# A change to a kernel

A Trainium2 kernel in Tile for eight cores. Each change is traced through the code before it is run; then its result is given, and at the end why.

## The inputs

From the reference program:

~~~python
D_MODEL = 1024
BATCH = 1
SEQ = 256
DEPTH = 2
GRID_W = 64
CTX_LEN = 256
RMS_EPS = 1e-6
N_MOD = 9
D_FF = 2816
POOL_WINDOWS = (2, 4, 8, 16)
POOL_GROUPS = len(POOL_WINDOWS)
POOL_DIM = D_MODEL // 2
POOL_GROUP_DIM = POOL_DIM // POOL_GROUPS
MLA_HEADS = D_MODEL // 128
QK_NOPE_DIM = 64
QK_ROPE_DIM = 32
QK_HEAD_DIM = QK_NOPE_DIM + QK_ROPE_DIM
V_HEAD_DIM = 64
Q_LORA_RANK = 768
KV_LORA_RANK = 256
ROPE_AXIS_DIM = QK_ROPE_DIM // 2
ROPE_THETA = 10000.0
ATTN_SCALE = 1.0 / math.sqrt(QK_HEAD_DIM)
QBLOCK = 128
AB_IN_DIM = POOL_DIM + Q_LORA_RANK + KV_LORA_RANK + QK_ROPE_DIM
AB_OUT_DIM = POOL_DIM + MLA_HEADS * V_HEAD_DIM
CONV_DIM = D_MODEL
CONV_WIDTH = 3
N_EVEN = (DEPTH + 1) // 2
N_ODD = DEPTH // 2
kernel_name = 'hybrid_pool_mla_shortconv_dit_block'
_drawn_inputs = setup_float32
def setup_float32(seed: int = 0) -> dict:
    key = jax.random.key(0)
    ks = jax.random.split(key, 24)
    def nrm(k, shape, scale):
        return jax.random.normal(k, shape, jnp.float32) * scale
    D, F = D_MODEL, D_FF
    return {
        'x': nrm(ks[0], (BATCH, SEQ, D), 1.0),
        'c': nrm(ks[1], (BATCH, D), 1.0),
        'ctx': nrm(ks[2], (BATCH, CTX_LEN, D), 1.0),
        'c_ctx': nrm(ks[3], (D,), 1.0),
        'norm_g': 1.0 + nrm(ks[4], (DEPTH, 3, D), 0.02),
        'w_mod': nrm(ks[5], (DEPTH, D, N_MOD * D), 0.5 * D ** -0.5),
        'b_mod': nrm(ks[6], (DEPTH, N_MOD * D), 0.02),
        'ffn_w_gate': nrm(ks[7], (DEPTH, 2, D, F), D ** -0.5),
        'ffn_w_up': nrm(ks[8], (DEPTH, 2, D, F), D ** -0.5),
        'ffn_w_down': nrm(ks[9], (DEPTH, 2, F, D), F ** -0.5),
        'ab_w_in': nrm(ks[10], (N_EVEN, D, AB_IN_DIM), D ** -0.5),
        'pool_w': nrm(ks[11], (N_EVEN, POOL_GROUPS, POOL_GROUP_DIM, POOL_GROUP_DIM), POOL_GROUP_DIM ** -0.5),
        'pool_scale': 1.0 + nrm(ks[12], (N_EVEN, POOL_DIM), 0.1),
        'q_norm_g': 1.0 + nrm(ks[13], (N_EVEN, Q_LORA_RANK), 0.02),
        'w_uq': nrm(ks[14], (N_EVEN, Q_LORA_RANK, MLA_HEADS * QK_HEAD_DIM), Q_LORA_RANK ** -0.5),
        'kv_norm_g': 1.0 + nrm(ks[15], (N_EVEN, KV_LORA_RANK), 0.02),
        'w_ukv': nrm(ks[16], (N_EVEN, KV_LORA_RANK, MLA_HEADS * (QK_NOPE_DIM + V_HEAD_DIM)), KV_LORA_RANK ** -0.5),
        'ab_w_out': nrm(ks[17], (N_EVEN, AB_OUT_DIM, D), AB_OUT_DIM ** -0.5),
        'conv_w_in': nrm(ks[18], (N_ODD, D, 3 * CONV_DIM), D ** -0.5),
        'conv_w': nrm(ks[19], (N_ODD, CONV_WIDTH, CONV_DIM), CONV_WIDTH ** -0.5),
        'conv_w_out': nrm(ks[20], (N_ODD, CONV_DIM, D), CONV_DIM ** -0.5),
        'final_norm_g': 1.0 + nrm(ks[21], (D,), 0.02),
    }
def setup_float32(seed=0):
    import zlib
    import numpy as np
    out = dict(_drawn_inputs(seed))
    spreads = {}
    factors = {'ctx': 4.654,
     'norm_g': 3.898,
     'q_norm_g': 8.0,
     'w_uq': 2.669,
     'kv_norm_g': 8.0,
     'final_norm_g': 2.765}
    for name, (base, spread) in spreads.items():
        noise = np.random.default_rng([zlib.crc32(name.encode()), seed]).standard_normal(out[name].shape)
        drawn = base * np.exp(spread * noise) if base else spread * noise
        out[name] = __import__('jax').numpy.asarray(drawn.astype(out[name].dtype))
    for name, factor in factors.items():
        out[name] = (out[name] * factor).astype(out[name].dtype)
    return out
def setup_inputs():
    return {k: jnp.asarray(v).astype(jnp.bfloat16) for k, v in setup_float32(0).items()}
~~~

## The kernel

This version passes the check below. Parts that the changes do not touch are left out, as marked.

~~~python
import math
import numpy as np
import ml_dtypes
from concourse import mybir
import concourse.bass as bass
BF = mybir.dt.bfloat16
FH = mybir.dt.float16
F32 = mybir.dt.float32
I32 = mybir.dt.int32
AF = mybir.ActivationFunctionType
ALU = mybir.AluOpType
AX = mybir.AxisListType
GROUPS = [list(range(8))]
ALL = ("core_a", "core_b", "hbm")
EPS = 1e-6
SCALE = 1.0 / math.sqrt(96.0)
FB = 2
W1, W2, WM = 16, 8, 12
T = 16
def input_shard_spec():
    return {
        "x": (None, ALL, None),
# ... lines 23 to 36 left out
def _perm():
    return np.array([32 * R + 16 * h + t for h in range(2) for R in range(8) for t in range(T)])
def _rope():
    tok = np.arange(256)
    f = np.power(np.float32(10000.0), -np.arange(0, 16, 2, dtype=np.float32) / np.float32(16))
    ar = (tok // 64)[:, None].astype(np.float32) * f
    ac = (tok % 64)[:, None].astype(np.float32) * f
    cos = np.concatenate([np.cos(ar), np.cos(ar), np.cos(ac), np.cos(ac)], 1)
    sin = np.concatenate([np.sin(ar), np.sin(ar), np.sin(ac), np.sin(ac)], 1)
    return cos.astype(np.float32), sin.astype(np.float32)
# ... lines 47 to 59 left out
def kernel(tc, ins, outs):
    E = mybir.EngineType
    with tc.manual_schedule(engines={E.PE, E.DVE, E.Activation, E.Pool, E.SP}):
        _body(tc, ins, outs)
def _body(tc, ins, outs):
    nc = tc.nc
    out = outs[0]
    P = 128
# ... lines 68 to 71 left out
    two = np.tile(np.eye(32), (2, 2))
    sel_d = nc.inline_tensor(np.concatenate([np.tile(np.eye(T), (8, 1)), np.concatenate([two, 0 * two], 0)], 1).astype(bf), name="c_sel")
# ... lines 74 to 78 left out
    with tc.sbuf_pool(name="sb", bufs=1) as sb, tc.psum_pool(name="ps", bufs=1) as pp:
        V, A, TE, G = nc.vector, nc.scalar, nc.tensor, nc.gpsimd
        def tile(shape, dt, name):
            return sb.tile(list(shape), dt, name=name)
        def rot(shape, dt, name, bufs=2):
            return sb.tile(list(shape), dt, name=name, tag=name, bufs=bufs)
        def ptile(shape, dt, tag):
            return pp.tile(list(shape), dt, name="ps_" + tag, tag=tag, bufs=2 if tag in "gu" else 1)
        def after(dma, ins_):
            tc.add_manual_dep(dma.ins, ins_.ins.name, mybir.DependencyInfo(mybir.DependencyClass.Sync, mybir.DependencyReason.DATA), reason="pace")
        shared = []
        def rtile(shape, dt, name):
            t = tile(shape, dt, name)
            shared.append(t)
            return t
        NMOD = (32, 64, 24, 24, 24, 24)
        r_mod = [rtile([P, 8, n], F32, f"r_mod{i}") for i, n in enumerate(NMOD)]
        NU, NR = 14, 14
# ... lines 97 to 117 left out
        A.dma_start(out=cc2[:, 1:2], in_=ins["c_ctx"][:].rearrange("(p o) -> p o", o=1))
# ... lines 119 to 122 left out
        def load_mod(w, l, k, c0, c1, step=1024):
            for c in range(c0, c1, step):
                nc.sync.dma_start(out=w[:, c:c + step], in_=ins["w_mod"][l, :, k * 3072 + c:k * 3072 + c + step])
        ident = tile([P, P], BF, "ident")
        A.activation(out=junk[:, 1:2], in_=junk[:, 0:1], func=AF.Silu)
        A.dma_start(out=ident[:], in_=ident_d[:, :])
# ... lines 129 to 134 left out
        A.activation(out=scf[:], in_=cc2[:], func=AF.Silu)
# ... lines 136 to 197 left out
        with tc.collective(replica_groups=GROUPS, shared_outs=[t[:] for t in shared], sems=nsem) as cc:
            sems = iter(cc.sems)
            def gather(dst, src, pattern, **sizes):
                s = next(sems)
                inc = cc.remote_dma_broadcast_einops(dst, src, remote_sem=s, repeat=pattern, sizes=sizes)
                cc.wait_inc(s, inc, acquire=[dst])
            def scatter(dst, src, pattern, **sizes):
                s = next(sems)
                inc = cc.remote_dma_broadcast_einops(dst, src, remote_sem=s, rearrange=pattern, sizes=sizes)
                cc.wait_inc(s, inc, acquire=[dst])
            iu, ip = iter(r_u), iter(r_p)
            FC = ((0, 128), (1, 128), (2, 96))
            t3 = lambda ap: ap.rearrange("p (r t) -> p r t", t=T)
            def bc8(ap, n=T):
                return ap.unsqueeze(2).to_broadcast([P, 8, n])
# ... lines 213 to 217 left out
            def mod_mm(idx, w, at, cols, j0, j1, tag="u", defer=False):
                n = (j1 - j0) * cols
                pm = ptile([P, 2 * n], F32, tag)
                for j in range(j0, j1):
                    o = 2 * cols * (j - j0)
                    TE.matmul(pm[:, o:o + 2 * cols], w[:, j * P:(j + 1) * P], scv[:, 0:2 * cols], start=True, stop=True)
                f = lambda: V.tensor_reduce(out=msend[idx][:, at // 2:at // 2 + n], in_=pm[:].rearrange("p (n w) -> p n w", w=2), axis=AX.X, op=ALU.add)
                return f if defer else f()
            def mod_send(idx):
                gather(r_mod[idx][:], msend[idx][:], "R p f -> S p R f")
            def mod_sum(idx):
                md = tile([P, NMOD[idx]], F32, f"modsum{idx}")
                V.tensor_reduce(out=md[:], in_=r_mod[idx][:].rearrange("p r f -> p f r"), axis=AX.X, op=ALU.add)
                return md
            bT, last = {}, {}
            SH, GS, GT = {}, {}, {}
            def ss_coef(key, l, k, m):
                mb = tile([P, 16], F32, "mb" + "%d%d%s" % key)
                V.tensor_tensor(out=mb[:], in0=m, in1=bT[l][:, k * 24:k * 24 + 16], op=ALU.add)
                gs = tile([P, 8], F32, "gs" + "%d%d%s" % key)
                V.scalar_tensor_tensor(out=gs[:], in0=mb[:, 8:16], scalar=1.0, in1=ng(l, k), op0=ALU.add, op1=ALU.mult)
                GS[key], SH[key] = gs[:], mb[:, 0:8]
            def gate_coef(key, l, k, m, mul):
                g2 = tile([P, 8], F32, "gt" + "%d%d%s" % key)
                V.tensor_tensor(out=g2[:], in0=m, in1=bT[l][:, k * 24 + 16:k * 24 + 24], op=ALU.add)
                if mul != 1.0:
                    V.tensor_scalar(out=g2[:], in0=g2[:], scalar1=mul, scalar2=None, op0=ALU.mult)
                GT[key] = g2[:]
# ... lines 246 to 260 left out
            def square(h):
                sq = rot([P, 8, T], BF, "sq", 4)
                V.tensor_tensor(out=sq[:], in0=h[:], in1=h[:], op=ALU.mult)
                return sq
            def mean_sq(sq):
                pms = ptile([P, T], F32, "st")
                TE.matmul(pms[:], epsl[:, 0:P], epsl[:, P:P + T], start=True, stop=False)
                for c in range(8):
                    TE.matmul(pms[:], ones[:], sq[:, c, :], start=False, stop=(c == 7))
                return pms
            def mean_sq2(sq):
                pms = ptile([P, 2 * T], F32, "st")
                TE.matmul(pms[:], epsl[:, 0:P], epsl[:, P:P + 2 * T], start=True, stop=False)
                for c in range(8):
                    TE.matmul(pms[:], ones[:], sq[:, c, :, :].rearrange("p a t -> p (a t)"), start=False, stop=(c == 7))
                return pms[:, 0:T], pms[:, T:2 * T]
            def stats(h):
                return mean_sq(square(h))
            def rs_b(rs):
                return rs[:].unsqueeze(1).to_broadcast([P, 8, T])
            def scaled(h, key):
                hg = rot([P, 8, T], F32, "hn", 4)
                V.tensor_tensor(out=hg[:], in0=h[:], in1=bc8(GS[key]), op=ALU.mult)
                return hg
            def norm_tail(*jobs, mid=None):
                normed(*((hg[:], hg, pms) for hg, pms, key in jobs), mid=mid)
                us = rot([P, len(jobs), 8, T], FH, "us%d" % len(jobs), 4 if len(jobs) == 1 else 1)
                for i, (hg, pms, key) in enumerate(jobs):
                    V.tensor_tensor(out=us[:, i], in0=hg[:], in1=bc8(SH[key]), op=ALU.add)
                last["own"] = us
                out = [send_u(us[:, i]) for i in range(len(jobs))]
                return out if len(jobs) > 1 else out[0]
            def norm_own(hg, pms, key, out):
                normed((hg[:], hg, pms))
                V.tensor_tensor(out=out, in0=hg[:], in1=bc8(SH[key]), op=ALU.add)
# ... lines 296 to 310 left out
            def send_u(us):
                d = next(iu)
                gather(d[:].rearrange("p r c t -> p r (c t)"), us.rearrange("p c t -> p (c t)"), "R p f -> S p R f")
                return d
            def sum_up(d):
                y = ptile([P, 8, T], F32, "y")
                for c in range(8):
                    TE.matmul(y[:, c, :], d[c // 4][:, (c % 4) * P:(c % 4 + 1) * P], sel[:, 0:T], start=True, stop=True)
                return y
            def update(h, d, gkey, y=None):
                y = sum_up(d) if y is None else y
                tmp = rot([P, 8, T], F32, "tmp")
                i = V.tensor_tensor(out=tmp[:], in0=y[:], in1=bc8(GT[gkey]), op=ALU.mult)
                V.tensor_tensor(out=h[:], in0=h[:], in1=tmp[:], op=ALU.add)
                return i
            def down(pairs, n, tag="o"):
                po = ptile([P, 512], F32, "o%d" % n if tag == "o" else tag)
                for i, (a, b) in enumerate(pairs):
                    TE.matmul(po[:], a, b[:, n * 512:(n + 1) * 512], start=(i == 0), stop=(i == len(pairs) - 1))
                return po
            def push(po, n, d, eng):
                pt = rot([P, 512], FH, "part%d" % n)
                i = (A.copy if eng is A else V.tensor_copy)(out=pt[:], in_=po[:])
                scatter(d[n][:], pt[:], "R (S t) f -> S (R t) f", t=T)
                last["push"] = i
            class Half:
                def __init__(self, u, w, tag="y"):
                    self.tag = tag
                    self.u, (self.wg, self.wu, self.wd) = u, w
                    self.sg = rot([P, 3, P], F32, "sg")
                    self.hh = rot([P, 3, P], FH, "hh")
                def mm(self, ps, w, ch, m):
                    for k in range(8):
                        TE.matmul(t3(ps), w[:, k, ch * P:ch * P + m], self.u[:, :, k, :], start=(k == 0), stop=(k == 7))
                def g(self, a=0, b=3):
                    if a == 0:
                        self.pg = ptile([P, 3, P], F32, "g")
                    for ch, m in FC[a:b]:
                        self.mm(self.pg[0:m, ch, :], self.wg, ch, m)
                    if b == 3:
                        A.activation(out=self.sg[:, 0:2, :], in_=self.pg[:, 0:2, :], func=AF.Silu)
                        A.activation(out=self.sg[0:96, 2, :], in_=self.pg[0:96, 2, :], func=AF.Silu)
                def up(self):
                    self.up_mm(0)
                    self.up_mm(1)
                    self.up_hh()
                    self.up_mm(2)
                def up_mm(self, ch):
                    if ch == 0:
                        self.pu = ptile([P, 2, P], F32, "u")
                    if ch < 2:
                        self.mm(self.pu[:, ch, :], self.wu, ch, P)
                        return
                    pv = ptile([96, P], F32, self.tag)
                    self.mm(pv[:], self.wu, 2, 96)
                    V.scalar_tensor_tensor(out=self.hh[0:96, 2, :], in0=pv[:], scalar=1.0 / 16, in1=self.sg[0:96, 2, :],
                                           op0=ALU.mult, op1=ALU.mult)
                def up_hh(self):
                    V.scalar_tensor_tensor(out=self.hh[:, 0:2, :], in0=self.pu[:], scalar=1.0 / 16, in1=self.sg[:, 0:2, :],
                                           op0=ALU.mult, op1=ALU.mult)
                def down(self, d):
                    for n in range(2):
                        push(down([(self.hh[0:m, ch, :], self.wd[0:m, ch, :]) for ch, m in FC], n), n, d, A)
                def down_both(self, d):
                    po = [ptile([P, 512], F32, "o%d" % n) for n in range(2)]
                    for n, ch in ((0, 0), (0, 1), (1, 0), (0, 2), (1, 1), (1, 2)):
                        m = FC[ch][1]
                        TE.matmul(po[n][:], self.hh[0:m, ch, :], self.wd[0:m, ch, n * 512:(n + 1) * 512], start=(ch == 0), stop=(ch == 2))
                        if ch == 2:
                            push(po[n], n, d, A)
            def warm(n, tag="g", w=P):
                d = ptile([P, 512], F32, tag)
                for _ in range(n):
                    TE.matmul(d[:, 0:w], ones[:], warmer[:, 0:w], start=True, stop=True)
# ... lines 385 to 402 left out
            def mod0(j0, j1):
                for j in range(j0, j1):
                    TE.matmul(pm[:].rearrange("p a b c -> p (a b c)")[:, 4 * j:4 * j + 4], wm0[0][:, j * P:(j + 1) * P], scv[:, 0:4], start=True, stop=True)
# ... lines 406 to 427 left out
            def sum0(s, si):
                V.tensor_reduce(out=m0[s][:], in_=r_mod[0][:].rearrange("p r (f a) -> p a f r", a=2)[:, si], axis=AX.X, op=ALU.add)
# ... lines 430 to 447 left out
            H = {n: Half(u0[n], w_a0, "o1") for n, s in order}
# ... lines 449 to 470 left out
            def coefs1(s, si):
                gate_coef((0, 0, s), 0, 0, m1v[:, 0:8, si], 8.0)
                ss_coef((0, 1, s), 0, 1, m1v[:, 8:24, si])
# ... lines 474 to 516 left out
            class KV:
                def __init__(self, i):
                    self.i, self.n = i, 2 * T
                    self.pz = ptile([P, 4, 2 * T], F32, "g")
                def z(self, u):
                    a, b = ((0, 64), (32, 96))[self.i]
                    rows = (slice(0, 64), slice(64, 128))[self.i]
                    for c in range(2):
                        for k in range(8):
                            TE.matmul(t3(self.pz[:, c, :]), w_kv[:, k, c * P:(c + 1) * P], u[:, :, k, :], start=(k == 0), stop=(k == 7))
                    for k in range(8):
                        TE.matmul(t3(self.pz[rows, 2, :]), wkr[:, k, a:b], u[:, :, k, :], start=(k == 0), stop=(k == 7))
                def zev(self):
                    n = self.n
                    self.sq = tile([P, 2, n], BF, f"kvsq{self.i}")
                    A.activation(out=self.sq[:], in_=self.pz[:, 0:2, :], func=AF.Square)
                    self.hz = tile([P, 2, n], F32, f"kvhz{self.i}")
                    self.last = A.copy(out=self.hz[:], in_=self.pz[:, 0:2, :])
                    if self.i == 0:
                        self.kt = tile([64, n], FH, "kvkt")
                        V.tensor_tensor(out=self.kt[:], in0=self.pz[0:64, 2, :], in1=ktab[:], op=ALU.mult)
                    else:
                        A.copy(out=snd[self.i][64:128, 2, :], in_=self.pz[64:128, 2, :])
                def ss(self, tag):
                    n = self.n
                    self.ps = ptile([P, n], F32, tag)
                    TE.matmul(self.ps[:], epsl[:, 0:P], epsl[:, P:P + n], start=True, stop=False)
                    for c in range(2):
                        TE.matmul(self.ps[:], ones4[:], self.sq[:, c, :], start=False, stop=(c == 1))
                    if self.i == 0:
                        TE.matmul(self.pz[64:128, 3, :], sel[0:64, 16:80], self.kt[:], start=True, stop=True)
                        A.copy(out=snd[0][64:128, 2, :], in_=self.pz[64:128, 3, :])
                def norm(self, fill=()):
                    n = self.n
# ... lines 551 to 564 left out
                def keys(self, tag):
                    r, n, o = r_kv[self.i], self.n, 256 * self.i
                    pk = ptile([P, 8, n], F32, tag)
                    for c in range(3):
                        TE.matmul(pk[:], wk3[:, c, :], r[:, :, c, :], start=(c == 0), stop=(c == 2))
                    A.copy(out=kx[:, o:o + 8 * n], in_=pk[:].rearrange("p r t -> p (r t)"))
                def gap(self):
                    n = self.n
                    self.zv = tile([P, 2, 8, n], FH, f"kvzv{self.i}")
                    G.tensor_copy(out=self.zv[:], in_=r_kv[self.i][:, :, 0:2, :].rearrange("p r c t -> p c r t"))
                def vals(self, tag, copy):
                    n, o = self.n, 256 * self.i
                    nb, z = 8 * n // P, self.zv[:].rearrange("p c r t -> p c (r t)")
                    pv = ptile([P, nb, 64], F32, tag)
                    for b in range(nb):
                        for c in range(2):
                            TE.matmul(pv[:, b, :], z[:, c, b * P:(b + 1) * P], wv[:, c, :], start=(c == 0), stop=(c == 1))
                    copy(out=vt[:, o // P:o // P + nb, :], in_=pv[:])
            zp = tile([P, 2, P], FH, "zp")
            zw = tile([P, 2, 64], FH, "zw")
            def zq(h):
                pz = ptile([96, P], F32, "o%d" % h)
                for k in range(8):
                    TE.matmul(t3(pz[:]), w_q[:, k, :], uh[h][:, :, k, :], start=(k == 0), stop=(k == 7))
                zs = rot([96, P], FH, "zqs")
                A.copy(out=zs[:], in_=pz[:])
                gather(r_zq[h][:], zs[:], "R p f -> S p R f")
                sq = rot([96, P], BF, "sqq")
                A.activation(out=sq[:], in_=pz[:], func=AF.Square)
                return sq
            sss = tile([P, 2], F32, "sss")
            def ssq(*sq):
                ps = ptile([P, 2], F32, "st")
                for h in range(2):
                    TE.matmul(ps[:, h:h + 1], sq[h][:], ones4[0:96, 0:1], start=True, stop=True)
                return ps
            def ssq_send(ps):
                i = V.tensor_copy(out=sss[:], in_=ps[:])
                gather(r_ss[:], sss[:], "R p f -> S p R f")
                return i
            def pool_z(h):
                pz = ptile([P, P], F32, "u")
                for k in range(8):
                    TE.matmul(t3(pz[:]), w_pl[:, k, :], uh[h][:, :, k, :], start=(k == 0), stop=(k == 7))
                A.copy(out=zp[:, h, :], in_=pz[:])
            def pool_w():
                pw = ptile([P, 2, 64], F32, "y")
                for h in range(2):
                    TE.matmul(pw[:, h, :], zp[:, h, :], wpool[:], start=True, stop=True)
                A.copy(out=zw[:], in_=pw[:])
            wm1 = [None] * 3
            wci = tile([P, 8, 3, P], BF, "wci")
            wco = tile([P, 1024], BF, "wco")
            def load_l1(k, n=384):
                wm1[k] = rot([P, 3072], BF, "wm", 3)
                for c in range(0, 3072, n):
                    yield nc.sync.dma_start(out=wm1[k][:, c:c + n], in_=ins["w_mod"][1, :, k * 3072 + c:k * 3072 + c + n])
            def load_more():
                for c in range(1152, 3072, 384):
                    yield nc.sync.dma_start(out=wm0[2][:, c:c + 384], in_=ins["w_mod"][0, :, 2 * 3072 + c:2 * 3072 + c + 384])
                yield nc.sync.dma_start(out=wpool[:], in_=ins["pool_w"][0, 0])
                yield nc.sync.dma_start(out=band[:], in_=band_d[bass.ds(pid, 1), :, :, :].rearrange("o p h f -> (o p) h f"))
                yield nc.sync.dma_start(out=wo[0:64, :], in_=ins["ab_w_out"][0, bass.ds(pid * 64 + 512, 64), :])
                yield nc.sync.dma_start(out=wo[64:128, :], in_=ins["ab_w_out"][0, bass.ds(pid * 64, 64), :])
            def load_conv():
                n = 2
                for j in (1, 2, 0):
                    for k in range(0, 8, n):
                        yield nc.sync.dma_start(out=wci[:, k:k + n, j, :], in_=ins["conv_w_in"][0, k * P:(k + n) * P, bass.ds(pid * 128 + j * 1024, 128)]
                                                .rearrange("(k p) f -> p k f", p=P))
            def load_wco():
                for c in (0, 512):
                    yield nc.sync.dma_start(out=wco[:, c:c + 512], in_=ins["conv_w_out"][0, :, c:c + 512])
            def run(gen, n=99, gate=None):
                for i in range(n):
                    dma = next(gen, None)
                    if dma is None:
                        return
                    if gate is not None and i == 0:
                        after(dma, gate)
            sqA = zq(0)
            sqB = zq(1)
# ... lines 647 to 655 left out
            update(hT["gB"], rp["gB"], (0, 0, "g"), yg)
            run(load_more(), gate=ssq_send(ps_ss))
            w_b0, g_b0 = load_ffn(0, 1, pairs="u")
            run(g_b0)
            run(load_l1(0))
            sq, hg = square(hT["gB"]), scaled(hT["gB"], (0, 1, "g"))
            ycat = tile([P, 256], FH, "ycat")
            qx = tile([P, 256], FH, "qx")
            def q_of(h):
                pq = ptile([P, P], F32, "u")
                for c in range(8):
                    TE.matmul(pq[:], wq[:, c, :], r_zq[h][:, c, :], start=(c == 0), stop=(c == 7))
                return lambda: V.tensor_tensor(out=qx[:, h * P:(h + 1) * P], in0=pq[:], in1=qtab[:, h * P:(h + 1) * P], op=ALU.mult)
            KH = KV(0)
            KH.z(uo)
            KH.zev()
            stB = mean_sq(sq)
            q0 = q_of(0)
            KH.ss("y")
            q1 = q_of(1)
            norm_own(hg, stB, (0, 1, "g"), ug[:, 1])
            warm(5, "o0")
            KG = KV(1)
            KG.z(ug)
            KG.zev()
            KH.norm()
            def rs_q():
                x, y, r, q, z = (tile([P, 2], F32, "rq_" + n) for n in "xyrqz")
                return [z[:, 0:1], z[:, 1:2]], (
                    lambda: V.tensor_reduce(out=x[:], in_=r_ss[:].rearrange("p r h -> p h r"), axis=AX.X, op=ALU.add),
                    lambda: V.tensor_scalar(out=x[:], in0=x[:], scalar1=1.0 / 3.0 / SCALE / SCALE, scalar2=EPS / SCALE / SCALE, op0=ALU.mult, op1=ALU.add),
                    lambda: V.tensor_scalar(out=y[:].bitcast(I32), in0=x[:].bitcast(I32), scalar1=-0.5, scalar2=1594953728.0, op0=ALU.mult, op1=ALU.add),
                    lambda: V.tensor_tensor(out=r[:], in0=x[:], in1=y[:], op=ALU.mult),
                    lambda: V.tensor_tensor(out=r[:], in0=r[:], in1=y[:], op=ALU.mult),
                    lambda: V.scalar_tensor_tensor(out=q[:], in0=r[:], scalar=-2.2533052, in1=r[:], op0=ALU.add, op1=ALU.mult),
                    lambda: V.scalar_tensor_tensor(out=z[:], in0=q[:], scalar=2.2825189, in1=y[:], op0=ALU.add, op1=ALU.mult))
            s_ps, pr, ri, prT, mx = {}, {}, {}, {}, {}
            def scores(h):
                s_ps[h] = ptile([P, 512], F32, "g")
                TE.matmul(s_ps[h][:], qx[:, h * P:(h + 1) * P], kx[:], start=True, stop=True)
            def smax(h):
                mx[h] = tile([P, 1], F32, f"mx{h}")
                V.reduce_max(out=mx[h][:], in_=s_ps[h][:], axis=AX.X)
            def soft(h):
                nmx = tile([P, 1], F32, f"nmx{h}")
                V.scalar_tensor_tensor(out=nmx[:], in0=mx[h][:], scalar=-1.0, in1=rsq[h], op0=ALU.mult, op1=ALU.mult)
                pr[h] = tile([P, 512], FH, f"pr{h}")
                sm = tile([P, 1], F32, f"sm{h}")
                A.activation(out=pr[h][:], in_=s_ps[h][:], func=AF.Exp, bias=nmx[:], scale=rsq[h], accum_out=sm[:])
                ri[h] = (sm, tile([P, 1], F32, f"ri{h}"))
            def prob(h):
                V.reciprocal(out=ri[h][1][:], in_=ri[h][0][:])
                V.tensor_scalar(out=pr[h][:], in0=pr[h][:], scalar1=ri[h][1][:], scalar2=None, op0=ALU.mult)
                pT = ptile([P, 4, P], FH, "u")
                for j in range(4):
                    TE.transpose(pT[:, j, :], pr[h][:, j * P:(j + 1) * P], identh[:])
                return pT
            def prob_ev(h, pT, copy):
                prT[h] = tile([P, 4, P], FH, f"prT{h}")
                copy(out=prT[h][:], in_=pT[:])
            def pv(h):
                o_ps = ptile([64, P], F32, ("y", "st")[h])
                for j in range(4):
                    TE.matmul(o_ps[:], vt[:, j, :], prT[h][:, j, :], start=(j == 0), stop=(j == 3))
                A.copy(out=ycat[0:64, h * P:(h + 1) * P], in_=o_ps[:])
            def proj(h, eng):
                for n in range(2):
                    push(down([(ycat[:, h * P:(h + 1) * P], wo[:])], n, "og"[h]), n, d[h], eng[n])
            warm(3, "o0")
            KG.ss("st")
            pool_z(1)
            rsq, steps = rs_q()
            q0()
            KG.norm(steps)
            steps[-1]()
            q1()
            KH.keys("o1")
            warm(8, "o0")
            pool_w()
            mod_mm(2, wm0[2], 0, 1, 0, 24, "st")
            mod_send(2)
            KH.gap()
            py = ptile([64, 256], F32, "o0")
            for h in range(2):
                TE.matmul(py[:], zw[:, h, :], band[:, h, :], start=(h == 0), stop=(h == 1))
            V.tensor_scalar(out=ycat[64:128, :], in0=py[:], scalar1=tabB[0:64, 85:86], scalar2=None, op0=ALU.mult)
            KG.keys("y")
            scores(0)
            KG.gap()
            smax(0)
            scores(1)
            KH.vals("o1", A.copy)
            soft(0)
            warm(20, "o0")
            smax(1)
            soft(1)
            KG.vals("y", V.tensor_copy)
            warm(8, "o0")
            pT0 = prob(0)
            pT1 = prob(1)
            prob_ev(0, pT0, V.tensor_copy)
            pv(0)
            prob_ev(1, pT1, V.tensor_copy)
            pv(1)
            d = [next(ip), next(ip)]
            md2 = mod_sum(2)
            ss_coef((0, 2, "h"), 0, 2, md2[:, 0:16])
            gate_coef((0, 2, "h"), 0, 2, md2[:, 16:24], 8.0)
            proj(0, (A, V))
            proj(1, (A, V))
            warm(14, "o0")
            A.activation(out=junk[:, 1:2], in_=junk[:, 0:1], func=AF.Silu)
            HN = ("hA", "hB")
            class Late:
                def __init__(self, d, gkey, key, n="hB"):
                    self.d, self.gkey, self.key, self.n = d, gkey, key, n
                def a(self):
                    update(hT[self.n], self.d, self.gkey)
                    self.sq, self.hg = square(hT[self.n]), scaled(hT[self.n], self.key)
                def b(self):
                    self.st = mean_sq(self.sq)
                def c(self, mid=None):
                    return norm_tail((self.hg, self.st, self.key), mid=mid)
            i = update(hT["hA"], d[0], (0, 1, "h"))
            w_a1, g_a1 = load_ffn(1, 0, dd=256)
            run(g_a1, 4, gate=i)
            run(load_l1(1))
            run(g_a1)
            w_b1, g_b1 = load_ffn(1, 1)
            red = [mod_mm(3, wm1[0], 0, 1, 0, 24, defer=True)]
            warm(6, "o0")
            sq, hg = square(hT["hA"]), scaled(hT["hA"], (0, 2, "h"))
            for f in red:
                f()
            stA = mean_sq(sq)
            us = [norm_tail((hg, stA, (0, 2, "h")))]
            late = Late(d[1], (0, 1, "h"), (0, 2, "h"))
            late.a()
            warm(24)
            mod_send(3)
            def late_mod(k):
                def f():
                    mod_mm(3 + k, wm1[k], 0, 1, 0, 24)
                    mod_send(3 + k)
                    warm(6)
                return f
            def late_coefs(k):
                def f():
                    md = mod_sum(3 + k)
                    ss_coef((1, k, "h"), 1, k, md[:, 0:16])
                    gate_coef((1, k, "h"), 1, k, md[:, 16:24], 64.0 if k == 1 else 8.0)
                return f
            def ffn_stage(us, w, gkey, key, late, mid=None, end=None, first=True, L=Late):
                X = Half(us[0], w)
                d = [next(ip), next(ip)]
                if hasattr(late, "sq"):
                    late.b()
                    us.append(late.c())
                    warm(8 if first else 5)
                    X.g()
                    X.up()
                else:
                    X.g(0, 2)
                    late.a()
                    X.g(2, 3)
                    X.up_mm(0)
                    late.b()
                    X.up_mm(1)
                    us.append(late.c(X.up_hh))
                    X.up_mm(2)
                X.down_both(d[0])
                if mid:
                    mid()
                Y = Half(us[1], w)
                Y.g()
                LA = L(d[0], gkey, key, "hA")
                if first:
                    LA.a()
                Y.up_mm(0)
                Y.up_mm(1)
                Y.up_hh()
                if first:
                    LA.b()
                    a = LA.c(lambda: Y.up_mm(2))
                else:
                    Y.up_mm(2)
                    LA.a()
                Y.down_both(d[1])
                if not first:
                    LA.b()
                    a = LA.c()
                if end:
                    end()
                else:
                    warm(W1)
                return [a], L(d[1], gkey, key)
            us, late = ffn_stage(us, w_b0, (0, 2, "h"), (1, 0, "h"), late, late_coefs(0), late_mod(1))
            g_conv = load_conv()
            run(g_conv, 9, gate=last["push"])
            def mid1():
                run(load_l1(2), gate=last["push"])
                run(g_conv)
                run(load_wco())
                late_coefs(1)()
            us, late = ffn_stage(us, w_a1, (1, 0, "h"), (1, 1, "h"), late, mid1, late_mod(2))
            zc = tile([P, 258], FH, "zc")
            V.memset(zc[:], 0.0)
            identf = tile([P, P], F32, "identf")
            V.tensor_copy(out=identf[:], in_=ident[:])
            selw = tile([P, 240], BF, "selw")
            V.memset(selw[:], 0.0)
            V.tensor_copy(out=selw[:, 112:128], in_=sel[:, 0:T])
            selm = tile([P, 8, T], F32, "selm")
            V.tensor_scalar(out=selm[:], in0=sel[:, 0:T].unsqueeze(1).to_broadcast([P, 8, T]), scalar1=1.0 / 1024.0, scalar2=None, op0=ALU.mult)
            nat = lambda ap, h: ap.rearrange("p (r h t) -> p h r t", h=2, t=T)[:, h]
            taps = tile([P, 3, P], FH, "taps")
            for w in range(3):
                G.tensor_scalar(out=taps[:, w, :], in0=identh[:], scalar1=tabB[:, 82 + w:83 + w], scalar2=None, op0=ALU.mult)
            bg = tile([P, 2, P], F32, "bg")
            for h in range(2):
                pc = [ptile([P, P], F32, t) for t in ("g", "u", "g")]
                for j in (1, 2, 0):
                    for k in range(8):
                        TE.matmul(t3(pc[j][:]), wci[:, k, j, :], us[h][:, :, k, :], start=(k == 0), stop=(k == 7))
                    if (h, j) == (0, 1):
                        late.a()
                    if (h, j) == (0, 2):
                        late.b()
                        us.append(late.c())
                        late_coefs(2)()
                cg = tile([P, P], F32, f"cg{h}")
                i = A.copy(out=cg[:], in_=pc[1][:])
                if h == 0:
                    run(g_b1, 6, gate=i)
                i = V.tensor_tensor(out=nat(zc[:, 1:257], h), in0=t3(pc[2][:]), in1=t3(cg[:]), op=ALU.mult)
                A.copy(out=bg[:, h, :], in_=pc[0][:])
                warm((16, 0)[h], "o0")
                if h == 0:
                    run(g_b1, 8, gate=i)
            yb = tile([P, 2, P], FH, "yb")
            d = [next(ip), next(ip)]
            yc = []
            for h in range(2):
                yc.append(ptile([P, P], F32, ("st", "y")[h]))
                for w in range(3):
                    TE.matmul(t3(yc[h][:]), taps[:, w, :], nat(zc[:, w:w + 256], h), start=(w == 0), stop=(w == 2))
                V.scalar_tensor_tensor(out=yb[:, h, :], in0=yc[h][:], scalar=1.0 / 64, in1=bg[:, h, :], op0=ALU.mult, op1=ALU.mult)
            for h in range(2):
                for n in range(2):
                    push(down([(yb[:, h, :], wco[:])], n, "og"[h]), n, d[h], (A, V)[n])
                if h == 0:
                    run(g_b1, gate=last["push"])
            warm(16, "o0")
            rT = tile([P, 4, P], F32, "rT")
            rh = {n: rT[:, i, :] for i, n in enumerate(("hB", "hA", "g", "f"))}
            wide = {}
            for n, ap in (("g", GT[(1, 2, "h")]), ("f", fg)):
                wide[n] = tile([P, 8, T], F32, "wide_" + n)
                G.tensor_copy(out=wide[n][:], in_=bc8(ap))
            def rows(tag, i, *aps):
                ps = ptile([P, len(aps), P], F32, tag)
                for j, ap in enumerate(aps):
                    TE.transpose(ps[:, j, :], ap.rearrange("p c t -> p (c t)"), identf[:])
                A.copy(out=rT[:, i:i + len(aps), :], in_=ps[:])
            update(hT["hA"], d[0], (1, 1, "h"))
            sq = square(hT["hA"])
            hg = scaled(hT["hA"], (1, 2, "h"))
            warm(11, "o0")
            st = mean_sq(sq)
            warm(4)
            us = [norm_tail((hg, st, (1, 2, "h")))]
            rows("u", 1, hT["hA"][:], wide["g"][:], wide["f"][:])
            late = Late(d[1], (1, 1, "h"), (1, 2, "h"))
            late.a()
            warm(10)
            rows("u", 0, hT["hB"][:])
            class Fin:
                def __init__(self, d, gkey, key, n="hB"):
                    self.d, self.n, self.h = d, n, HN.index(n)
                def a(self):
                    y = ptile([P, P], F32, "g")
                    for c in range(8):
                        TE.matmul(y[:], selw[:, 112 - T * c:240 - T * c], self.d[c // 4][:, (c % 4) * P:(c % 4 + 1) * P], start=(c == 0), stop=(c == 7))
                    t, self.hg = (tile([P, P], F32, f"{n}{self.h}") for n in ("ft", "fg"))
                    self.ss = tile([P, 1], F32, f"fss{self.h}")
                    V.tensor_tensor(out=t[:], in0=y[:], in1=rh["g"], op=ALU.mult)
                    V.tensor_tensor(out=t[:], in0=t[:], in1=rh[self.n], op=ALU.add)
                    V.scalar_tensor_tensor(out=self.hg[:], in0=t[:], scalar=1.0, in1=t[:], op0=ALU.mult, op1=ALU.mult, accum_out=self.ss[:])
                    V.tensor_tensor(out=self.hg[:], in0=t[:], in1=rh["f"], op=ALU.mult)
                def b(self):
                    self.st = ptile([P, 1], F32, "st")
                    TE.matmul(self.st[:], epsl[:, 0:P], epsl[:, P:P + 1], start=True, stop=False)
                    TE.matmul(self.st[:], selm[:].rearrange("p c t -> p (c t)"), self.ss[:], start=False, stop=True)
                def c(self, mid=None):
                    y, r, q = (tile([P, 1], F32, f"{n}{self.h}") for n in ("fy", "fr", "fq"))
                    V.tensor_scalar(out=y[:].bitcast(I32), in0=self.st[:].bitcast(I32), scalar1=-0.5, scalar2=1594953728.0, op0=ALU.mult, op1=ALU.add)
                    V.tensor_scalar(out=r[:], in0=self.st[:], scalar1=y[:], scalar2=y[:], op0=ALU.mult, op1=ALU.mult)
                    V.tensor_scalar(out=self.hg[:], in0=self.hg[:], scalar1=y[:], scalar2=None, op0=ALU.mult)
                    V.scalar_tensor_tensor(out=q[:], in0=r[:], scalar=-2.2533052, in1=r[:], op0=ALU.add, op1=ALU.mult)
                    fs = tile([P, P], BF, f"fs{self.h}")
                    V.scalar_tensor_tensor(out=fs[:], in0=q[:].to_broadcast([P, P]), scalar=2.2825189, in1=self.hg[:], op0=ALU.add, op1=ALU.mult)
                    gather(r_fin[self.h][:].rearrange("p (c f) -> p c f", c=8), fs[:], "R (c t) f -> S (R t) c f", c=8)
                    nc.sync.dma_start(out=out[0].rearrange("(r h t) d -> h r t d", h=2, t=T)[self.h], in_=r_fin[self.h][:])
            us, late = ffn_stage(us, w_b1, (1, 2, "h"), None, late, first=False, L=Fin)
            late.a()
            warm(12)
            late.b()
            warm(12)
            late.c()
~~~

## The check

Each version is built for the chip and then run in the instruction-level simulator with its race detector on. The run must end, and the outputs must be finite and agree with the reference within bounds. A version can fail by a data race, a semaphore race, a deadlock, NaN or inf, wrong values, a read of memory that it has not written, or a refusal by the build. The simulator fills memory that was never written with NaN and refuses most reads of bytes that still belong to an earlier tile. Tile gives a tile its slot at its first write; tiles of one tag take their slots in the order in which the code first writes them, while other ready work may be reordered; a deadlock over slots is found when the kernel is built.

## Change 1, to the kernel above

~~~diff
--- before.py
+++ after.py
@@ -854,8 +854,7 @@
             run(g_conv, 9, gate=last["push"])
             def mid1():
                 run(load_l1(2), gate=last["push"])
-                run(g_conv)
-                run(load_wco())
+                run(g_conv, 2)
                 late_coefs(1)()
             us, late = ffn_stage(us, w_a1, (1, 0, "h"), (1, 1, "h"), late, mid1, late_mod(2))
             zc = tile([P, 258], FH, "zc")
@@ -886,7 +885,9 @@
                 cg = tile([P, P], F32, f"cg{h}")
                 i = A.copy(out=cg[:], in_=pc[1][:])
                 if h == 0:
-                    run(g_b1, 6, gate=i)
+                    run(g_conv, gate=i)
+                    run(load_wco())
+                    run(g_b1, 4)
                 i = V.tensor_tensor(out=nat(zc[:, 1:257], h), in0=t3(pc[2][:]), in1=t3(cg[:]), op=ALU.mult)
                 A.copy(out=bg[:, h, :], in_=pc[0][:])
                 warm((16, 0)[h], "o0")
~~~

### Trace

1. The diff, hunk by hunk.
 - In `mid1`, `run(g_conv)` becomes `run(g_conv, 2)` and `run(load_wco())` goes. This touches `wci` [128, 8, 3, 128] and `wco` [128, 1024], both SBUF, written from the SP queue.
 - In the conv loop at `h == 0`, `run(g_b1, 6, gate=i)` becomes `run(g_conv, gate=i)`, `run(load_wco())` and `run(g_b1, 4)`. The gate `i` is `A.copy(out=cg[:], in_=pc[1][:])`. No PSUM tag, shape or remote semaphore changes.

2. Count of the generator. `load_conv` has `n = 2`, `for j in (1, 2, 0)`, `for k in range(0, 8, n)`, so it yields 3 x 4 = 12 DMAs.
 - Trips 1 to 4 write `wci[:, 0:2 .. 6:8, 1, :]`.
 - Trips 5 to 8 write the same for j = 2.
 - Trips 9 to 12 write j = 0, with k = 0, 2, 4, 6.

3. Who consumes it. `run(gen, n)` calls `next` n times.
 - `run(g_conv, 9, gate=last["push"])` takes trips 1 to 9, ending with `wci[:, 0:2, 0, :]`.
 - `run(g_conv, 2)` in `mid1` takes trips 10 and 11, `wci[:, 2:4, 0, :]` and `wci[:, 4:6, 0, :]`.
 - Trip 12, `wci[:, 6:8, 0, :]`, is left for the run in the conv loop.

 `mid1` is called once, as `mid()` in the second `ffn_stage`, so no further trip is taken there.

4. Is the last slice written before its first read? In the conv loop at h = 0, `for j in (1, 2, 0)` issues `TE.matmul(t3(pc[j][:]), wci[:, k, j, :], us[h][:, :, k, :], ...)` for k = 0..7.
 - j = 1 reads trips 1 to 4, and j = 2 reads trips 5 to 8. Both are covered by the first run.
 - j = 0 reads k = 0, 1 (trip 9), k = 2, 3 (trip 10), k = 4, 5 (trip 11), then k = 6, 7.

 The entire j loop stands above `cg = tile(...)`, and `run(g_conv, gate=i)` comes after the copy into `cg`. So the matmuls for (h, j) = (0, 0), k = 6 and 7 are written in the code ahead of the only DMA that fills `wci[:, 6:8, 0, :]`.

5. Could dependency tracking put the DMA first? Dependencies follow the order in which instructions are traced. A read traced before a write makes the write wait for the read, so the DMA is held behind those two matmuls; the gate on `A.copy` adds another wait to it. The kernel also runs under `tc.manual_schedule`. Nothing makes the matmuls wait for trip 12.

6. Could those bytes have been written under the name earlier? `wci = tile([P, 8, 3, P], BF, "wci")` is made once with bufs=1, and `load_conv` is its only writer in the printed lines. Its slot exists from trip 1, but partitions 0..127 of indices 6:8, j = 0 hold nothing. The matmul with k = 6 takes unwritten stationary operands into `pc[0]`. From there `A.copy(out=bg[:, 0, :], in_=pc[0][:])` carries them to `yb` and the output, if the read itself is let through.

7. Would h = 1 suffer too? Its matmuls follow trip 12 in the code and wait on that DMA, so they read good weights. The fault is confined to h = 0.

8. The moved `load_wco`. Its two DMAs cover columns 0:512 and 512:1024. The first reader is `down([(yb[:, h, :], wco[:])], n, "og"[h])`, after both conv trips. The loads precede it in the code, so that read is ordered.

9. The `g_b1` split. Four loads, then `run(g_b1, 8, gate=i)`, then `run(g_b1, gate=last["push"])` with n = 99, which drains whatever remains before `w_b1` is used in the last `ffn_stage`. The lines of `load_ffn` are left out, but the drain makes up the two loads dropped from the first group.

10. Does the new gate close a cycle? Trip 12 waits for `A.copy` of `pc[1]`, which waits only for the j = 1 matmuls, and for the k = 6, 7 reads of j = 0. None of these waits on a later SP DMA: trips 1 to 11 are already queued ahead. SP moves on, so no hang arises.

11. Weighing. The moved `wco` and `g_b1` loads stay ahead of their readers. The twelfth `wci` load does not: h = 0, j = 0, k = 6, 7 reads 2 x 128 columns that no instruction has written, on every schedule. NaN in `bg` would be the follow-on, but the read comes first. The forecast is a read of unwritten memory.

Verdict before the run: it reads memory that it has not written, or goes out of bounds (chance of passing: 3 in 100).

### Result

The version read memory that it had not written, or went out of bounds.

~~~text
concourse.bass_interp.WorkerFailure: Worker process crashed during simulation: 1 (exit code 1), 2 (exit code 1), 3 (exit code 1), 4 (exit code 1), 5 (exit code 1), 6 (exit code 1), 7 (exit code 1), 8 (exit code 1)
Worker 1 raised RuntimeError: Attempt to read data for sbuf tensor wci_870 (id: 170) accessed memory that's uninitialized
(The other workers' errors are in this exception's `raised`, and on stderr.)
~~~

## Trying a fix

Steps 3 and 4 found it: `wci_870` is the tile `wci`, and its only unwritten part before the h = 0, j = 0 matmuls at k = 6, 7 is trip 12 of `load_conv`, left behind by `run(g_conv, 2)`. Worker 1 is one of eight that failed alike.

~~~diff
--- before.py
+++ after.py
@@ -855,5 +855,5 @@
             def mid1():
                 run(load_l1(2), gate=last["push"])
-                run(g_conv, 2)
+                run(g_conv, 3)
                 late_coefs(1)()
             us, late = ffn_stage(us, w_a1, (1, 0, "h"), (1, 1, "h"), late, mid1, late_mod(2))
@@ -886,6 +886,5 @@
                 i = A.copy(out=cg[:], in_=pc[1][:])
                 if h == 0:
-                    run(g_conv, gate=i)
-                    run(load_wco())
+                    run(load_wco(), gate=i)
                     run(g_b1, 4)
                 i = V.tensor_tensor(out=nat(zc[:, 1:257], h), in0=t3(pc[2][:]), in1=t3(cg[:]), op=ALU.mult)
~~~

With 9 + 3 = 12 trips taken before the conv loop, every slice of `wci` is written ahead of its readers. The two `wco` loads stay late, the first now carrying the gate on `A.copy`, and precede `down`. The 4 + 8 loads of `g_b1` plus the final drain leave none out. The gate waits for conv matmuls and a copy that need no later SP load. The left-out `load_ffn` is the small remaining risk. Chance of passing: 94 in 100.

The patched version passed the check.

The pass confirms that three trips in `mid1` complete `wci` before its first read; the patched version was not run on a chip. The patch cures the fault. It gives up the late twelfth load and keeps `wco` late, with the gate on `A.copy`, and `run(g_b1, 4)`. No run tested the moved gate alone. The try named the left-out `load_ffn` as a risk; its lines stay unprinted, and the printed code shows no second place to mend. That the eight workers "failed alike" is more than the message prints: it gives exit code 1 for all eight, but the error text of worker 1 alone.

## Why change 1 failed

Dependencies follow trace order, which is code order: a DMA traced after a read of its bytes waits for that read, and the read cannot wait for the DMA. In the first kernel `mid1` drained the generator with `run(g_conv)` before the conv loop.

A chip would be harmed too, by the code: it would multiply by leftover SBUF bytes for a quarter of the j = 0 contraction at h = 0 (not run).

The trace in hindsight. The forecast was right. Step 4 decided it, on the count of step 3. Step 9 touched the left-out `load_ffn` and rested only on the printed drain, `run(g_b1, gate=last["push"])`. Step 10 is too narrow where it says that the copy of `pc[1]` waits "only" for the j = 1 matmuls: ScalarE's queue is strictly first in, first out, so the copy also stands behind the earlier work on that engine. The result settles step 6: the read was refused, so nothing shows what would have followed in `bg`. The patched version keeps `run(g_b1, 4)` and the late load of `wco`, to which it moves the gate (`run(load_wco(), gate=i)`); that bears out steps 8 and 9 in the simulator.

To carry over. When a change splits a generator of loads over several places, count its yields against every consumer and check that each slice is loaded, in code order, before the first loop trip that reads it.
